# A change to a kernel

A Trainium2 kernel in Tile for eight cores. Each change is traced through the code before it is run; then its result is given, and at the end why.

## The inputs

From the reference program:

~~~python
D_MODEL = 2048
BATCH = 1
SEQ = 256
DEPTH = 1
SSM_EXPAND = 2
D_INNER = SSM_EXPAND * D_MODEL
SSM_HEAD_DIM = 64
SSM_HEADS = D_INNER // SSM_HEAD_DIM
SSM_GROUPS = 8
SSM_STATE = 128
SSM_CONV = 4
SSM_CHUNK = 128
SSM_GN = SSM_GROUPS * SSM_STATE
SSM_CONV_DIM = D_INNER + 2 * SSM_GN
ATTN_HEADS = 32
ATTN_KV_HEADS = 4
ATTN_HEAD_DIM = 64
ATTN_GROUP = ATTN_HEADS // ATTN_KV_HEADS
ATTN_WIDTH = ATTN_HEADS * ATTN_HEAD_DIM
KV_WIDTH = ATTN_KV_HEADS * ATTN_HEAD_DIM
WINDOW = 128
N_BRANCH = 2
D_FF = 5632
FFN_CONV = 3
NORM_EPS = 1e-5
IN_SPLITS = (D_INNER, D_INNER + SSM_CONV_DIM, D_INNER + SSM_CONV_DIM + SSM_HEADS,
             D_INNER + SSM_CONV_DIM + SSM_HEADS + ATTN_WIDTH,
             D_INNER + SSM_CONV_DIM + SSM_HEADS + ATTN_WIDTH + KV_WIDTH,
             D_INNER + SSM_CONV_DIM + SSM_HEADS + ATTN_WIDTH + 2 * KV_WIDTH)
IN_PROJ_DIM = D_INNER + SSM_CONV_DIM + SSM_HEADS + ATTN_WIDTH + 2 * KV_WIDTH + N_BRANCH * D_MODEL
def setup_float32(seed: int = 0) -> dict:
    key = jax.random.key(0)
    ks = jax.random.split(key, 20)
    f32 = jnp.float32
    L = DEPTH
    def nrm(k, shape, scale):
        return jax.random.normal(k, shape, f32) * scale
    dt0 = jnp.exp(jax.random.uniform(ks[5], (L, SSM_HEADS), f32, np.log(1e-3), np.log(1e-1)))
    dt_bias = dt0 + jnp.log(-jnp.expm1(-dt0))
    return {
        'x': nrm(ks[0], (BATCH, SEQ, D_MODEL), 1.0),
        'attn_norm_w': 1.0 + nrm(ks[1], (L, D_MODEL), 0.02),
        'w_in': nrm(ks[2], (L, D_MODEL, IN_PROJ_DIM), D_MODEL ** -0.5),
        'ssm_conv_w': nrm(ks[3], (L, SSM_CONV, SSM_CONV_DIM), SSM_CONV ** -0.5),
        'ssm_conv_b': nrm(ks[4], (L, SSM_CONV_DIM), 0.02),
        'dt_bias': dt_bias,
        'a_log': jnp.log(jax.random.uniform(ks[6], (L, SSM_HEADS), f32, 1.0, 16.0)),
        'd_skip': 1.0 + nrm(ks[7], (L, SSM_HEADS), 0.02),
        'ssm_norm_w': 1.0 + nrm(ks[8], (L, D_INNER), 0.02),
        'attn_sinks': nrm(ks[9], (L, ATTN_HEADS), 0.5),
        'w_ssm_out': nrm(ks[10], (L, D_INNER, D_MODEL), D_INNER ** -0.5),
        'w_attn_out': nrm(ks[11], (L, ATTN_WIDTH, D_MODEL), ATTN_WIDTH ** -0.5),
        'w_o': nrm(ks[12], (L, D_MODEL, D_MODEL), D_MODEL ** -0.5),
        'ffn_norm_w': 1.0 + nrm(ks[13], (L, D_MODEL), 0.02),
        'w_ffn_in': nrm(ks[14], (L, D_MODEL, 2 * D_FF), D_MODEL ** -0.5),
        'ffn_conv_w': nrm(ks[15], (L, FFN_CONV, D_FF), FFN_CONV ** -0.5),
        'ffn_conv_b': nrm(ks[16], (L, D_FF), 0.02),
        'w_ffn_out': nrm(ks[17], (L, D_FF, D_MODEL), D_FF ** -0.5),
        'final_norm_w': 1.0 + nrm(ks[18], (D_MODEL,), 0.02),
    }
def setup_float32(seed=0):
    import zlib
    import numpy as np
    out = dict(_drawn_inputs(seed))
    spreads = {}
    factors = {'attn_norm_w': 3.119,
     'ssm_conv_b': 3.874,
     'd_skip': 64.0,
     'ssm_norm_w': 5.382,
     'attn_sinks': 12.249,
     'ffn_norm_w': 3.886,
     'ffn_conv_b': 5.672,
     'final_norm_w': 8.07}
    for name, (base, spread) in spreads.items():
        noise = np.random.default_rng([zlib.crc32(name.encode()), seed]).standard_normal(out[name].shape)
        drawn = base * np.exp(spread * noise) if base else spread * noise
        out[name] = __import__('jax').numpy.asarray(drawn.astype(out[name].dtype))
    for name, factor in factors.items():
        out[name] = (out[name] * factor).astype(out[name].dtype)
    return out
def setup_inputs():
    return {k: jnp.asarray(v).astype(jnp.bfloat16) for k, v in setup_float32(0).items()}
~~~

## The kernel

This version passes the check below. Parts that the changes do not touch are left out, as marked.

~~~python
import ml_dtypes
import numpy as np
import concourse.bass as bass
from concourse import mybir
BF = mybir.dt.bfloat16
F32 = mybir.dt.float32
ALU = mybir.AluOpType
ACT = mybir.ActivationFunctionType
AX = mybir.AxisListType
G8 = [list(range(8))]
EPS = 1e-5
BIG = 1.0e30
# ... lines 13 to 15 left out
HP = 264
def input_shard_spec():
    return {}
def kernel(tc, ins, outs):
    nc = tc.nc
    V, S, P, PE, SY = nc.vector, nc.scalar, nc.gpsimd, nc.tensor, nc.sync
    pid = nc.partition_id()
    x = ins["x"][0]
    w_in = ins["w_in"][0]
# ... lines 25 to 29 left out
    with fpool as fp, wpool as wp, apool as ap, pspool as ps, man:
        def mm(shape, dt=F32):
            return ps.tile(shape, dt, tag="mm", bufs=4, name="mm")
        def aux(shape, dt=F32):
            return ps.tile(shape, dt, tag="aux", bufs=4, name="aux")
        at_all = fp.tile([128, 8, 2, 256], BF, name="at_all")
        y_all = [fp.tile([128, 8, 4, 128], BF, name=f"y_all{m}") for m in range(2)]
        mx_all = [fp.tile([128, 8, 2, 128], BF, name=f"mx_all{m}") for m in range(2)]
        h_all = [y_all[m][:].rearrange("p r a b -> p (r a b)")[:, 0:8 * HP].rearrange("p (r a) -> p r a", r=8) for m in range(2)]
        rs_in = [at_all[:].rearrange("p r a b -> p (r a b)")[:, bass.ts(m, 2048)] for m in range(2)]
        fin = [mx_all[m][:].rearrange("p r a b -> p r (a b)") for m in range(2)]
        res_in = [fp.tile([128, 256], BF, name=f"res_in{m}") for m in range(2)]
        shared = [at_all] + y_all + mx_all + res_in
        with tc.collective(replica_groups=G8, shared_outs=[t[:] for t in shared], sems=13) as cc:
            body(tc, ins, outs, pid, cc, fp, wp, ap, mm, aux, at_all, y_all, mx_all, h_all, rs_in, res_in, fin)
def body(tc, ins, outs, pid, cc, fp, wp, ap, mm, aux, at_all, y_all, mx_all, h_all, rs_in, res_in, fin):
    nc = tc.nc
    V, S, P, PE, SY = nc.vector, nc.scalar, nc.gpsimd, nc.tensor, nc.sync
    x = ins["x"][0]
    w_in = ins["w_in"][0]
    sem = list(cc.sems)
    def gather(dst, src, i, pat):
        inc = cc.remote_dma_broadcast_einops(dst, src, remote_sem=sem[i], repeat=pat)
        cc.wait_inc(sem[i], inc, acquire=[dst])
    def a2a(dst, src, i, pat):
        inc = cc.remote_dma_broadcast_einops(dst, src, remote_sem=sem[i], rearrange=pat)
        cc.wait_inc(sem[i], inc, acquire=[dst])
    ident = fp.tile([128, 128], BF, name="ident")
    P.memset(ident[:], 0.0)
    P.affine_select(out=ident[:], in_=ident[:], pattern=[[-1, 128]], compare_op=ALU.not_equal, fill=1.0, base=0, channel_multiplier=1)
    mh = fp.tile([128, 2], F32, name="mh")
    P.memset(mh[:], -0.5)
    avg = fp.tile([128, 1], BF, name="avg")
    P.memset(avg[:], 1.0 / 2048.0)
    ones32 = fp.tile([128, 128], F32, name="ones32")
    P.memset(ones32[:], 1.0)
    x_tok = fp.tile([128, 2, 2048], BF, tag="xs8", name="x_tok")
    for c in range(4):
        SY.dma_start(out=x_tok[:, :, bass.ts(c, 512)],
# ... lines 69 to 82 stand in the diff
    dist_np = (r128[:, None] - np.arange(256)[None, :] + 128).astype(np.float32)
    dist_np = np.where((dist_np >= 0) & (dist_np < 128), dist_np, np.float32(BIG))
    cf_np = np.concatenate([np.eye(128, dtype=np.float32), dist_np], axis=1).astype(np.float32)
    cbf_np = np.concatenate([le, 1.0 - le, np.where(le > 0, 0.0, -BIG)], axis=1).astype(ml_dtypes.bfloat16)
    sel_np = np.zeros((128, 8, 128), np.float32)
    for r in range(8):
        for t in range(16):
            for b in range(8):
                sel_np[16 * r + t, b, 8 * t + b] = 1.0
    late_np = np.concatenate([2.0 * np.eye(128, dtype=np.float32), sel_np.reshape(128, 1024)], axis=1).astype(ml_dtypes.bfloat16)
    btm_np = (r128[:, None] // 8 == r128[None, :] // 8).astype(np.float32)
    cf = fp.tile([128, 384], F32, name="cf")
    cbf = fp.tile([128, 384], BF, name="cbf")
    identf, dist = cf[:, 0:128], cf[:, 128:384]
    tri, tgt, mneg = cbf[:, 0:128], cbf[:, 128:256], cbf[:, 256:384]
    def unit(shape):
        return wp.tile(shape, BF, tag="wu", bufs=NUNITS, name="wu")
    recent = []
    def wload(out, in_, throttle=2):
        ins_ = SY.dma_start(out=out, in_=in_).ins
        if throttle and len(recent) >= throttle:
            tc.add_manual_dep(ins_, recent[-throttle].name,
                              mybir.DependencyInfo(mybir.DependencyClass.Sync, mybir.DependencyReason.DATA), reason="throttle")
        recent.append(ins_)
    def ld_cols(dst, dram, off, n, throttle=2):
        for k in range(2):
            wload(dst[:, 8 * k:8 * k + 8, :], dram[1024 * k:1024 * k + 1024, bass.ds(off, n)].rearrange("(k p) c -> p k c", p=128), throttle)
    def ld_unit(dram, off, n=256, throttle=2):
        t = unit([128, 16, 256])
        ld_cols(t, dram, off, n, throttle)
        return t
    wx = [ld_unit(w_in, pid * 512 + (4096 + 256 * i), throttle=0) for i in range(2)]
    SY.dma_start(out=cf[:], in_=nc.inline_tensor(cf_np, name="cf_np")[:, :])
    SY.dma_start(out=cbf[:], in_=nc.inline_tensor(cbf_np, name="cbf_np")[:, :])
    wdt = wp.tile([128, 16, 8], BF, name="wdt")
    with nc.allow_non_contiguous_dma(reason="8 dt columns"):
        SY.dma_start(out=wdt[:], in_=w_in[:, bass.ds(pid * 8 + 10240, 8)].rearrange("(k p) c -> p k c", p=128))
    sm = fp.tile([128, 24], BF, name="sm")
    SY.dma_start(out=sm[:, 0:8], in_=ins["dt_bias"][0][bass.ds(pid * 8, 8)].partition_broadcast(128))
    SY.dma_start(out=sm[:, 8:16], in_=ins["a_log"][0][bass.ds(pid * 8, 8)].partition_broadcast(128))
    wbc = unit([128, 16, 256])
    for i in range(2):
        SY.dma_start(out=wbc[:, :, bass.ts(i, 128)], in_=w_in[:, bass.ds(pid * 128 + (8192 + 1024 * i), 128)].rearrange("(k p) c -> p k c", p=128))
    SY.dma_start(out=sm[:, 16:20], in_=ins["attn_sinks"][0][bass.ds(pid * 4, 4)].partition_broadcast(128))
    with nc.allow_non_contiguous_dma(reason="tiny"):
        for hh in range(2):
            SY.dma_start(out=sm[64 * hh:64 * hh + 64, 20:24],
                         in_=ins["d_skip"][0][bass.ds(pid * 8, 8)].rearrange("(j h) -> h j", h=2)[hh].partition_broadcast(64))
    slopes_np = np.exp2(-8.0 / 32 * np.arange(1, 33, dtype=np.float32)).astype(np.float32).reshape(8, 4)
    nsl = fp.tile([128, 4], F32, name="nsl")
    SY.dma_start(out=nsl[:], in_=nc.inline_tensor(-slopes_np, name="negslopes")[bass.ds(pid, 1), :].rearrange("a b -> (a b)").partition_broadcast(128))
    pk_n = ap.tile([6, 128], BF, tag="t1k", bufs=T1, name="pk_n")
    SY.dma_start(out=pk_n[0:4, :], in_=ins["ssm_norm_w"][0][bass.ds(pid * 512, 512)].rearrange("(r p) -> r p", p=128))
    SY.dma_start(out=pk_n[4:6, :], in_=ins["ffn_norm_w"][0][bass.ds(pid * 256, 256)].rearrange("(r p) -> r p", p=128))
    pk_f = ap.tile([4, 704], BF, tag="t2k", bufs=T2, name="pk_f")
    SY.dma_start(out=pk_f[0:3, :], in_=ins["ffn_conv_w"][0][:, bass.ds(pid * 704, 704)])
    SY.dma_start(out=pk_f[3:4, :], in_=ins["ffn_conv_b"][0][bass.ds(pid * 704, 704)].unsqueeze(0))
    wq = ld_unit(w_in, pid * 256 + 10304, throttle=0)
    wkv = wp.tile([128, 16, 128], BF, name="wkv")
    pid2 = pid // 2
    for i in range(2):
        SY.dma_start(out=wkv[:, :, 64 * i:64 * i + 64], in_=w_in[:, bass.ds(pid2 * 64 + (12352 + 256 * i), 64)].rearrange("(k p) c -> p k c", p=128))
    wz = [ld_unit(w_in, pid * 512 + 256 * i, throttle=0) for i in range(2)]
    wg = [ld_unit(w_in, pid * 256 + (12864 + 2048 * i)) for i in range(2)]
    wso = []
    for i in range(2):
        wso.append(ld_unit(ins["w_ssm_out"][0][2048 * i:2048 * i + 2048, :], pid * 256))
# ... lines 150 to 183 stand in the diff
    V.tensor_copy(anw[:], pt[:])
    xT = fp.tile([128, 16, 256], BF, tag="xt8", name="xT")
    for j in range(16):
        p = mm([128, 256], BF)
        for m in range(2):
            PE.transpose(p[:, bass.ts(m, 128)], x_tok[:, m, bass.ts(j, 128)], ident[:])
        if j % 2 == 0:
            V.tensor_scalar(xT[:, j, :], p[:], anw[:, j:j + 1], None, ALU.mult)
        else:
            S.activation(out=xT[:, j, :], in_=p[:], func=ACT.Copy, scale=anw[:, j:j + 1])
    ss = fp.tile([128, 2], F32, name="ss")
    scr_t = ap.tile([128, 2, 2048], BF, tag="j8", name="scr_t")
    S.activation(out=scr_t[:, 0, :], in_=x_tok[:, 0, :], func=ACT.Square, accum_out=ss[:, 0:1])
    V.scalar_tensor_tensor(out=scr_t[:, 1, :], in0=x_tok[:, 1, :], scalar=1.0, in1=x_tok[:, 1, :], op0=ALU.mult, op1=ALU.mult, accum_out=ss[:, 1:2])
    rt = fp.tile([128, 2], F32, name="rt")
    V.tensor_scalar(rt[:], ss[:], 1.0 / 2048.0, EPS, ALU.mult, ALU.add)
    P.tensor_tensor(rt[:], rt[:], mh[:], ALU.pow)
    dg = ap.tile([128, 2, 128], F32, tag="t1k", bufs=T1, name="dg")
    for m in range(2):
        V.tensor_scalar(dg[:, m, :], identf, rt[:, m:m + 1], None, ALU.mult)
    cpr = fp.tile([128, 6, 5], F32, name="cpr")
    pt = aux([128, 6, 8], BF)
    for i in range(6):
        PE.transpose(pt[:, i, 0:5], pk_c[:, bass.ts(i, 128)], ident[0:5, 0:5])
    V.tensor_scalar(cpr[:], pt[:, :, 0:5], 0.5, None, ALU.mult)
    dgw = fp.tile([128, 6, 4, 128], BF, tag="dg6", name="dgw")
    def conv_diag(i):
        for k in range(4):
            V.tensor_scalar(dgw[:, i, k, :], ident[:], cpr[:, i, k:k + 1], None, ALU.mult)
    conv_diag(0)
    conv_diag(1)
    def feat(w, c0, src=None):
        src = xT if src is None else src
        p = mm([128, 256])
        for k in range(16):
# ... lines 219 to 225 stand in the diff
        V.tensor_tensor(pre[:, i, 4:260], p[:], rbc[:], ALU.mult)
    def conv(i):
        q = aux([128, 256])
        for k in range(4):
            PE.matmul(q[:], lhsT=dgw[:, i, k, :], rhs=pre[:, i, 1 + k:257 + k], start=(k == 0), stop=(k == 3))
        hx = ap.tile([128, 256], F32, tag="t1k", bufs=T1, name="hx")
        th = ap.tile([128, 256], F32, tag="t1k", bufs=T1, name="th")
        S.activation(out=th[:], in_=q[:], func=ACT.Tanh, bias=cpr[:, i, 4:5])
        S.activation(out=hx[:], in_=q[:], func=ACT.Identity, bias=cpr[:, i, 4:5])
        V.scalar_tensor_tensor(out=xf[:, i, :], in0=th[:], scalar=1.0, in1=hx[:], op0=ALU.add, op1=ALU.mult)
    p0 = feat(wx[0], 0)
    p1 = feat(wx[0], 128)
    p2 = feat(wx[1], 0)
    prb = aux([128, 256])
    for m in range(2):
        PE.matmul(prb[:, bass.ts(m, 128)], lhsT=ones32[:], rhs=dg[:, m, :], start=True, stop=True)
    S.copy(rbc[:], prb[:])
    evict_pre(0, p0)
    evict_pre(1, p1)
    evict_pre(2, p2)
# ... lines 246 to 258 stand in the diff
            PE.matmul(pdt[:, m, :], lhsT=xT[:, k, bass.ts(m, 128)], rhs=wdt[:, k, :], start=(k == 0), stop=(k == 15))
    smf = fp.tile([128, 24], F32, name="smf")
    V.tensor_copy(smf[:], sm[:])
    ea = fp.tile([128, 8], F32, name="ea")
    S.activation(out=ea[:], in_=smf[:, 8:16], func=ACT.Exp)
    dtx = fp.tile([128, 2, 8], F32, name="dtx")
    for m in range(2):
        V.scalar_tensor_tensor(out=dtx[:, m, :], in0=pdt[:, m, :], scalar=rt[:, m:m + 1], in1=smf[:, 0:8], op0=ALU.mult, op1=ALU.add)
    dta = fp.tile([128, 2, 8], F32, name="dta")
    V.scalar_tensor_tensor(out=dta[:], in0=dtx[:], scalar=-1.0, in1=dtx[:], op0=ALU.mult, op1=ALU.max)
    S.activation(out=dta[:], in_=dta[:], func=ACT.Exp, scale=-1.0)
    S.activation(out=dta[:], in_=dta[:], func=ACT.Ln, bias=1.0)
    evict_pre(4, feat(wbc, 0))
    conv(2)
    dt = fp.tile([128, 2, 8], F32, name="dt")
    V.scalar_tensor_tensor(out=dt[:], in0=dtx[:], scalar=0.0, in1=dta[:], op0=ALU.max, op1=ALU.add)
    nad = fp.tile([128, 2, 8], BF, name="nad")
    ad = fp.tile([128, 2, 8], BF, name="ad")
    for m in range(2):
        V.tensor_tensor(nad[:, m, :], dt[:, m, :], ea[:], ALU.mult)
    V.tensor_scalar(ad[:], nad[:], -1.0, None, ALU.mult)
    adb = fp.tile([128, 512], BF, name="adb")
    P.tensor_copy(adb[:].rearrange("p (h d) -> p h d", d=64), ad[:, 1, :].unsqueeze(2).to_broadcast([128, 8, 64]))
    evict_pre(5, feat(wbc, 128))
    conv(3)
    dgd = fp.tile([128, 4, 128], BF, name="dgd")
    for j in range(4):
        V.tensor_scalar(dgd[:, j, :], ident[:], smf[:, 20 + j:21 + j], None, ALU.mult)
    nrm = fp.tile([128, 6], F32, name="nrm")
    fpr = fp.tile([128, 6, 4], F32, name="fpr")
    pt = aux([128, 8, 8], BF)
    PE.transpose(pt[:, 7, 0:6], pk_n[:], ident[0:6, 0:6])
    for i in range(6):
        n = 128 if i < 5 else 64
        PE.transpose(pt[0:n, i, 0:4], pk_f[:, 128 * i:128 * i + n], ident[0:4, 0:4])
    V.tensor_copy(nrm[:, 0:4], pt[:, 7, 0:4])
    V.tensor_scalar(nrm[:, 4:6], pt[:, 7, 4:6], 0.5, None, ALU.mult)
    V.tensor_copy(fpr[:, 0:5, :], pt[:, 0:5, 0:4])
    V.tensor_copy(fpr[0:64, 5, :], pt[0:64, 5, 0:4])
    qT = fp.tile([128, 2, 256], BF, name="qT")
    def q_tile(i):
        p = feat(wq, 128 * i, xN)
        S.activation(out=qT[:, i, :], in_=p[:], func=ACT.Copy, scale=0.125)
    zs = fp.tile([128, 4, 256], BF, name="zs")
    def z_tile(i):
        p = feat(wz[i // 2], 128 * (i % 2), xN)
        zt = ap.tile([128, 256], F32, tag="t1k", bufs=T1, name="zt")
        S.activation(out=zt[:], in_=p[:], func=ACT.Tanh, scale=0.5)
        V.scalar_tensor_tensor(out=zs[:, i, :], in0=zt[:], scalar=1.0, in1=p[:], op0=ALU.add, op1=ALU.mult)
    gth = fp.tile([128, 4, 256], BF, name="gth")
    def g_tile(i):
        p = feat(wg[i // 2], 128 * (i % 2), xN)
        S.activation(out=gth[:, i, :], in_=p[:], func=ACT.Tanh, scale=0.5)
    lgt = ap.tile([128, 4, 384], F32, tag="j8", name="lgt")
    at_mine = fp.tile([128, 2, 256], BF, name="at_mine")
    prs, dens = [], []
# ... lines 315 to 325 stand in the diff
        mx = ap.tile([128, 4], F32, name=f"mx{qb}")
        V.tensor_reduce(mx[:], lg, AX.X, ALU.max)
        nm = ap.tile([128, 4], F32, name=f"nm{qb}")
        V.tensor_tensor(nm[:], mx[:], smf[:, 16:20], ALU.max)
        sk = ap.tile([128, 4], F32, name=f"sk{qb}")
        V.tensor_tensor(sk[:], smf[:, 16:20], nm[:], ALU.subtract)
        V.tensor_scalar(nm[:], nm[:], -1.0, None, ALU.mult)
        S.activation(out=sk[:], in_=sk[:], func=ACT.Exp)
        pr = ap.tile([128, 4, nk], BF, tag="t2k", bufs=T2, name=f"pr{qb}")
        den = ap.tile([128, 4], F32, name=f"den{qb}")
        for h in range(4):
            S.activation(out=pr[:, h, :], in_=lg[:, h, :], func=ACT.Exp, bias=nm[:, h:h + 1], accum_out=den[:, h:h + 1])
        prs.append(pr)
        dens.append((den, sk))
    def softmax_b(qb):
        nk = 128 if qb == 0 else 256
        pr, (den, sk) = prs[qb], dens[qb]
        V.tensor_tensor(den[:], den[:], sk[:], ALU.add)
        V.reciprocal(den[:], den[:])
        V.tensor_tensor(pr[:], pr[:], den[:].unsqueeze(2).to_broadcast([128, 4, nk]), ALU.mult)
    def pv_T(qb):
        pTs = []
        for b in range(qb + 1):
            pT = aux([128, 4, 128], BF)
            for h in range(4):
                PE.transpose(pT[:, h, :], prs[qb][:, h, bass.ts(b, 128)], ident[:])
            pTs_b = ap.tile([128, 4, 128], BF, tag="t2k", bufs=T2, name=f"pT{qb}{b}")
            S.copy(pTs_b[:], pT[:])
            pTs.append(pTs_b)
        return pTs
    def pv(qb, pTs):
        po = aux([128, 2, 128])
        for hh in range(2):
            for b in range(qb + 1):
                PE.matmul(po[64 * hh:64 * hh + 64, :, :], lhsT=vtok[:, b, :],
                          rhs=pTs[b][:].rearrange("p (j e) l -> p e j l", e=2)[:, hh],
                          start=(b == 0), stop=(b == qb))
        V.tensor_copy(at_mine[:, :, bass.ts(qb, 128)], po[:])
    y_mine = [fp.tile([128, 4, 128], BF, name=f"y_mine{m}") for m in range(2)]
    ygs = [ap.tile([128, 4, 128], F32, tag="t2k", bufs=T2, name=f"yg{m}") for m in range(2)]
    sqs = [ap.tile([128, 4, 128], BF, tag="t1k", bufs=T1, name=f"sq{m}") for m in range(2)]
    def y_stat(m):
        pss = aux([128, 1])
        for j in range(4):
            PE.matmul(pss[:], lhsT=sqs[m][:, j, :], rhs=avg[:], start=(j == 0), stop=(j == 3))
        return rstd_diag(pss[:], 0.5)
    def rstd_diag(ms, scale):
        st = ap.tile([128, 1], F32, tag="st", bufs=2, name="st")
        V.tensor_scalar(st[:], ms, EPS, None, ALU.add)
        P.tensor_tensor(st[:], st[:], mh[:, 0:1], ALU.pow)
        dgh = ap.tile([128, 128], F32, tag="t1k", bufs=T1, name="dgh")
        V.tensor_scalar(dgh[:], identf, st[:], scale, ALU.mult, ALU.mult)
        return dgh
    def spread(dgh):
        pr2 = aux([128, 128])
        PE.matmul(pr2[:], lhsT=ones32[:], rhs=dgh[:], start=True, stop=True)
        rh = ap.tile([128, 128], F32, tag="rh", bufs=2, name="rh")
        S.copy(rh[:], pr2[:])
        return rh
    ygw = [ap.tile([128, 4, 128], BF, tag="t1k", bufs=T1, name=f"ygw{m}") for m in range(2)]
    def y_weight(m):
        for j in range(4):
            S.activation(out=ygw[m][:, j, :], in_=ygs[m][:, j, :], func=ACT.Copy, scale=nrm[:, j:j + 1])
    def y_out(m, dgh):
# ... lines 390 to 405 stand in the diff
    S.activation(out=dst8[:], in_=pa[:], func=ACT.Exp)
    Ls = [ap.tile([128, 8, 128], BF, tag="t2k", bufs=T2, name=f"L{m}") for m in range(2)]
    Ms = [ap.tile([128, 8, 128], BF, tag="t2k", bufs=T2, name=f"M{m}") for m in range(2)]
    def decay(m, hf):
        pg = aux([128, 4, 128])
        PE.matmul(pg[:], lhsT=ident[:], rhs=mneg.unsqueeze(1).to_broadcast([128, 4, 128]), start=True, stop=True, skip_group_check=True)
        PE.matmul(pg[:], lhsT=tri, rhs=nad[:, m, bass.ts(hf, 4)].unsqueeze(2).to_broadcast([128, 4, 128]), start=False, stop=True, skip_group_check=True)
        for h4 in range(4):
            h = hf * 4 + h4
            PE.matmul(pg[:, h4, :], lhsT=ad[:, m, h:h + 1].to_broadcast([128, 128]), rhs=tri, start=False, stop=True, skip_group_check=True)
        S.activation(out=Ls[m][:, bass.ts(hf, 4), :], in_=pg[:], func=ACT.Exp)
    cbT = fp.tile([128, 3, 128], BF, name="cbT")
    pcb = aux([128, 3, 128])
    for i, (sb, lb) in enumerate(((0, 0), (1, 1), (0, 1))):
        PE.matmul(pcb[:, i, :], lhsT=xf[:, 4, bass.ts(sb, 128)], rhs=xf[:, 5, bass.ts(lb, 128)], start=True, stop=True, skip_group_check=True)
    V.tensor_copy(cbT[:], pcb[:])
    def m_mult(m, hf):
        V.tensor_tensor(Ms[m][:, bass.ts(hf, 4), :], Ls[m][:, bass.ts(hf, 4), :], cbT[:, m, :].unsqueeze(1).to_broadcast([128, 4, 128]), ALU.mult)
    def y_diag(m):
        py = aux([128, 4, 128])
        for j in range(4):
            PE.matmul(py[:, j, :], lhsT=dgd[:, j, :], rhs=xf[:, j, bass.ts(m, 128)], start=(j == 0), stop=True, skip_group_check=True)
        for j in range(4):
            for hh in range(2):
# ... lines 430 to 462 stand in the diff
    pe1 = aux([128, 4, 128])
    for j in range(4):
        PE.matmul(pcr[:, j, :], lhsT=xs[:, 2 * j:2 * j + 2, :], rhs=cbT[:, 2, :], start=True, stop=True, skip_group_check=True)
        PE.matmul(pe1[:, j, :], lhsT=adb[:, bass.ts(j, 128)], rhs=tri, start=True, stop=True, skip_group_check=True)
    e1 = ap.tile([128, 4, 128], F32, tag="t2k", bufs=T2, name="e1")
    S.activation(out=e1[:], in_=pe1[:], func=ACT.Exp)
# ... lines 469 to 498 stand in the diff
        t1s, t2s = [None] * 2, [None] * 2
        def att(f):
            pA = mm([128, 128])
            for k in range(16):
                PE.matmul(pA[:], lhsT=wat[:, k, bass.ts(f, 128)], rhs=at_all[:, k // 2, k % 2, bass.ts(m, 128)], start=(k == 0), stop=(k == 15))
            t1s[f] = t1k("t1")
            V.scalar_tensor_tensor(out=t1s[f][:], in0=gth[:, 2 + f, bass.ts(m, 128)], scalar=1.0, in1=pA[:], op0=ALU.add, op1=ALU.mult)
# ... lines 506 to 512 stand in the diff
        for f in range(2):
            first(f)
        for f in range(2):
            second(f)
            V.tensor_tensor(mxm[:, f, :], t1s[f][:], t2s[f][:], ALU.add)
        gather(mx_all[m][:], mxm[:], 3 + m, "R p a b -> S p R a b")
# ... lines 519 to 524 stand in the diff
        pq = aux([128, 1])
        sq2s = []
        for f in range(2):
            pO = mm([128, 128])
            PE.matmul(pO[:], lhsT=x_own[:, m, bass.ts(f, 128)], rhs=ident2, start=True, stop=False)
            for k in range(16):
                PE.matmul(pO[:], lhsT=wo[:, k, bass.ts(f, 128)], rhs=mx_all[m][:, k // 2, k % 2, :], start=False, stop=(k == 15))
            sq2 = t1k("sq2", (128, 128), BF)
            S.activation(out=sq2[:], in_=pO[:], func=ACT.Square, scale=0.5)
            V.tensor_scalar(hm[:, bass.ts(f, 128)], pO[:], nrm[:, 4 + f:5 + f], None, ALU.mult)
            S.activation(out=hb16[:, f, :], in_=pO[:], func=ACT.Copy, scale=0.5)
            sq2s.append(sq2)
        for f in range(2):
            PE.matmul(pq[:], lhsT=sq2s[f][:], rhs=avg[:], start=(f == 0), stop=(f == 1))
        V.tensor_copy(hm[:, 256:257], pq[:])
        V.tensor_tensor(hm[:, 257:258], pq[:], hm[:, 256:257], ALU.subtract)
        gather(h_all[m], hm[:], 5 + m, "R p a -> S p R a")
        rms.append(hb16)
    def send_res(m):
        ptk = aux([128, 2, 128], BF)
        for f in range(2):
            PE.transpose(ptk[:, f, :], rms[m][:, f, :], ident[:])
        res_mine = t1k("res_mine", (128, 256), BF)
        V.tensor_copy(res_mine[:], ptk[:].rearrange("p a b -> p (a b)"))
# ... lines 549 to 554 stand in the diff
    hT = [gh[:, 1, m] for m in range(2)]
# ... lines 556 to 562 stand in the diff
        V.tensor_reduce(s8[:], h_all[m][:, :, 256:258], AX.XY, ALU.add)
        return rstd_diag(s8[:], 1.0)
# ... lines 565 to 587 stand in the diff
        for c in range(4):
            p = mm([128, 512])
            for k in range(6):
                lo = 0 if k < 5 else 64
                PE.matmul(p[:], lhsT=hT[m][lo:128, k, :], rhs=wfo[k // 2][lo:128, k % 2, bass.ts(c, 512)], start=(k == 0), stop=(k == 5))
            if c % 2 == 0:
                V.tensor_copy(part[:, bass.ts(c, 512)], p[:])
            else:
                S.copy(part[:, bass.ts(c, 512)], p[:])
            if c % 2 == 1 and m == 1:
                h = c // 2
                a2a(rs_in[m][:, bass.ts(h, 1024)], part[:, bass.ts(h, 1024)], 10 + 2 * h, "R (S t) c -> S (R t) c")
        if m == 0:
            a2a(rs_in[m], part, 9, "R (S t) c -> S (R t) c")
    def finish(m):
        po = aux([128, 256])
        for b in range(8):
            PE.matmul(po[:], lhsT=sel[:, b, :], rhs=rs_in[m][:, bass.ts(b, 256)], start=(b == 0), stop=(b == 7))
        h2 = t1k("h2", (128, 256))
        V.tensor_tensor(h2[:], po[:], res_in[m][:], ALU.add)
        sc = t1k("sc", (128, 256))
        s1 = ap.tile([128, 1], F32, name="s1", bufs=2)
        S.activation(out=sc[:], in_=h2[:], func=ACT.Square, accum_out=s1[:])
        p1 = aux([128, 1])
        PE.matmul(p1[:], lhsT=btm[:], rhs=s1[:], start=True, stop=True)
        r1 = ap.tile([128, 1], F32, name="r1", bufs=2)
        V.tensor_scalar(r1[:], p1[:], 1.0 / 2048.0, EPS, ALU.mult, ALU.add)
        P.tensor_tensor(r1[:], r1[:], mh[:, 0:1], ALU.pow)
        fo = t1k("fo", (128, 256), BF)
        V.scalar_tensor_tensor(out=fo[:], in0=h2[:], scalar=r1[:], in1=fw[:], op0=ALU.mult, op1=ALU.mult)
        gather(fin[m], fo[:], 8 if m == 0 else 11, "R p a -> S p R a")
# ... lines 619 to 638 stand in the diff
    finish(1)
~~~

## The check

Each version is built for the chip and then run in the instruction-level simulator with its race detector on. The run must end, and the outputs must be finite and agree with the reference within bounds. A version can fail by a data race, a semaphore race, a deadlock, NaN or inf, wrong values, a read of memory that it has not written, or a refusal by the build. The simulator fills memory that was never written with NaN and refuses most reads of bytes that still belong to an earlier tile. Tile gives a tile its slot at its first write; tiles of one tag take their slots in the order in which the code first writes them, while other ready work may be reordered; a deadlock over slots is found when the kernel is built. The race detector takes semaphore waits and drains, with what follows from them, as order. Queue order serves between TensorE's matmuls and transposes, except in the row-tile case below; on another engine it does not order a compute instruction's write after an earlier compute instruction's read, whatever the distance. It also counts as data races, when nothing orders them, two engines on one PSUM bank and 32-partition quadrant, reads included; two matmuls from different row tiles of one tiling mode into one bank and quadrant; and two Pool instructions in which different Q7 cores both read or both write the same 16 partitions, the cores being counted from each operand's start partition. A wait on an engine's compute instruction covers its earlier compute instructions. Most reads of SBUF or PSUM bytes last written under another tensor's name are refused, padding included.

## Change 1, to the kernel above

~~~diff
--- before.py
+++ after.py
@@ -69,14 +69,16 @@
                      in_=x[:, bass.ts(c, 512)].rearrange("(m p) c -> p m c", p=128))
     pk_a = ap.tile([16, 128], BF, tag="t1k", bufs=T1, name="pk_a")
     S.dma_start(out=pk_a[:], in_=ins["attn_norm_w"][0].rearrange("(r p) -> r p", p=128))
+    tbl = fp.tile([128, 2], F32, name="tbl")
+    S.activation(out=tbl[:], in_=mh[:], func=ACT.Tanh)
     cw = ins["ssm_conv_w"][0]
     cb = ins["ssm_conv_b"][0]
     pk_c = ap.tile([5, 768], BF, tag="t2k", bufs=T2, name="pk_c")
-    S.dma_start(out=pk_c[0:4, 0:512], in_=cw[:, bass.ds(pid * 512, 512)])
-    S.dma_start(out=pk_c[0:4, 512:768].rearrange("k (b n) -> k b n", b=2),
+    P.dma_start(out=pk_c[0:4, 0:512], in_=cw[:, bass.ds(pid * 512, 512)])
+    P.dma_start(out=pk_c[0:4, 512:768].rearrange("k (b n) -> k b n", b=2),
                 in_=cw[:, 4096:6144].rearrange("k (b n) -> k b n", b=2)[:, :, bass.ds(pid * 128, 128)])
-    S.dma_start(out=pk_c[4:5, 0:512], in_=cb[bass.ds(pid * 512, 512)].unsqueeze(0))
-    S.dma_start(out=pk_c[4:5, 512:768].rearrange("k (b n) -> k b n", b=2),
+    P.dma_start(out=pk_c[4:5, 0:512], in_=cb[bass.ds(pid * 512, 512)].unsqueeze(0))
+    P.dma_start(out=pk_c[4:5, 512:768].rearrange("k (b n) -> k b n", b=2),
                 in_=cb[4096:6144].rearrange("(k b n) -> k b n", k=1, b=2)[:, :, bass.ds(pid * 128, 128)])
     r128 = np.arange(128)
     le = (r128[:, None] <= r128[None, :]).astype(np.float32)
@@ -150,34 +152,46 @@
     wat = ld_unit(ins["w_attn_out"][0], pid * 256)
     x_own = fp.tile([128, 2, 256], BF, name="x_own")
     SY.dma_start(out=x_own[:], in_=x[:, bass.ds(pid * 256, 256)].rearrange("(m p) c -> p m c", p=128))
-    late = fp.tile([128, 1152], BF, name="late")
-    SY.dma_start(out=late[:], in_=nc.inline_tensor(late_np, name="late_np")[:, :])
-    ident2, sel = late[:, 0:128], late[:, 128:1152].rearrange("p (b c) -> p b c", b=8)
     btm = fp.tile([128, 128], F32, name="btm")
     SY.dma_start(out=btm[:], in_=nc.inline_tensor(btm_np, name="btm_np")[:, :])
     fw = fp.tile([128, 256], BF, name="fw")
     SY.dma_start(out=fw[:], in_=ins["final_norm_w"].rearrange("(b c) -> b c", b=8).unsqueeze(0).to_broadcast([16, 8, 256]))
     wo = ld_unit(ins["w_o"][0], pid * 256)
     wfi = ins["w_ffn_in"][0]
-    fg = [ld_unit(wfi, pid * 704 + 256 * i) for i in range(2)]
-    tt = unit([128, 16, 256])
-    for (o, off, n) in ((0, 512, 128), (128, 640, 64), (192, 5632 + 640, 64)):
-        wload(tt[:, :, o:o + n], wfi[:, bass.ds(pid * 704 + off, n)].rearrange("(k p) c -> p k c", p=128))
-    fg.append(tt)
-    fv = [ld_unit(wfi, pid * 704 + (5632 + 256 * i)) for i in range(2)]
-    tt = unit([128, 16, 256])
-    wload(tt[:, :, 0:128], wfi[:, bass.ds(pid * 704 + (5632 + 512), 128)].rearrange("(k p) c -> p k c", p=128))
-    fv.append(tt)
-    wfo = []
     wfo_d = ins["w_ffn_out"][0]
-    for i in range(3):
-        t = unit([128, 2, 2048])
-        wload(t[:, 0, :], wfo_d[bass.ds(pid * 704 + 256 * i, 128), :])
-        if i < 2:
-            wload(t[:, 1, :], wfo_d[bass.ds(pid * 704 + (256 * i + 128), 128), :])
-        else:
-            wload(t[64:128, 1, :], wfo_d[bass.ds(pid * 704 + 640, 64), :])
-        wfo.append(t)
+    pending = []
+    def later(dst, src):
+        pending.append((dst, src))
+    def issue(n, after=None):
+        for _ in range(min(n, len(pending))):
+            dst, src = pending.pop(0)
+            wload(dst, src)
+            if after is not None:
+                tc.add_manual_dep(recent[-1], after.ins.name,
+                                  mybir.DependencyInfo(mybir.DependencyClass.Sync, mybir.DependencyReason.DATA), reason="gate")
+    def later_cols(t, o, off, n):
+        for k in range(2):
+            later(t[:, 8 * k:8 * k + 8, o:o + n], wfi[1024 * k:1024 * k + 1024, bass.ds(pid * 704 + off, n)].rearrange("(k p) c -> p k c", p=128))
+    fg = [unit([128, 16, 256]) for _ in range(3)]
+    fv = [unit([128, 16, 256]) for _ in range(3)]
+    wfo = [unit([128, 2, 2048]) for _ in range(3)]
+    later_cols(fg[0], 0, 0, 256)
+    later_cols(fg[1], 0, 256, 256)
+    later_cols(fg[2], 0, 512, 128)
+    for (o, off) in ((128, 640), (192, 5632 + 640)):
+        later(fg[2][:, :, o:o + 64], wfi[:, bass.ds(pid * 704 + off, 64)].rearrange("(k p) c -> p k c", p=128))
+    later_cols(fv[0], 0, 5632, 256)
+    later_cols(fv[1], 0, 5632 + 256, 256)
+    later_cols(fv[2], 0, 5632 + 512, 128)
+    for i in range(5):
+        later(wfo[i // 2][:, i % 2, :], wfo_d[bass.ds(pid * 704 + 128 * i, 128), :])
+    later(wfo[2][64:128, 1, :], wfo_d[bass.ds(pid * 704 + 640, 64), :])
+    issue(6)
+    def warm(n):
+        t = aux([128, 4, 128])
+        for _ in range(n):
+            PE.matmul(t[:], lhsT=ident[:], rhs=ident[:].unsqueeze(1).to_broadcast([128, 4, 128]), start=True, stop=True, skip_group_check=True)
+    warm(4)
     anw = fp.tile([128, 16], F32, name="anw")
     pt = aux([128, 16], BF)
     PE.transpose(pt[:], pk_a[:], ident[0:16, 0:16])
@@ -219,7 +233,7 @@
             PE.matmul(p[:], lhsT=w[:, k, c0:c0 + 128], rhs=src[:, k, :], start=(k == 0), stop=(k == 15))
         return p
     xf = fp.tile([128, 6, 256], BF, name="xf")
-    pre = fp.tile([128, 6, 260], BF, name="pre")
+    pre = fp.tile([128, 6, 260], BF, tag="pl", name="pre")
     P.memset(pre[:, :, 0:4], 0.0)
     rbc = fp.tile([128, 256], F32, name="rbc")
     def evict_pre(i, p):
@@ -246,13 +260,19 @@
     conv_diag(2)
     conv_diag(3)
     xN = fp.tile([128, 16, 256], BF, tag="xs8", name="xN")
-    for j in range(4):
-        P.tensor_tensor(xN[:, 4 * j:4 * j + 4, :], xT[:, 4 * j:4 * j + 4, :], rbc[:].unsqueeze(1).to_broadcast([128, 4, 256]), ALU.mult)
+    def norm_x(eng, j):
+        eng.tensor_tensor(xN[:, 4 * j:4 * j + 4, :], xT[:, 4 * j:4 * j + 4, :], rbc[:].unsqueeze(1).to_broadcast([128, 4, 256]), ALU.mult)
+    for j in range(3):
+        norm_x(P, j)
+    sd = fp.tile([128, 4, 256], F32, name="sd")
+    for h in range(4):
+        P.tensor_scalar(sd[:, h, :], dist, nsl[:, h:h + 1], None, ALU.mult)
     evict_pre(3, feat(wx[1], 128))
     conv(0)
     conv(1)
     conv_diag(4)
     conv_diag(5)
+    norm_x(V, 3)
     pdt = aux([128, 2, 8])
     for m in range(2):
         for k in range(16):
@@ -315,11 +335,14 @@
     def scores(qb):
         nk = 128 if qb == 0 else 256
         lg = lgt[:, :, 128 * qb:128 * qb + nk]
-        for h in range(4):
-            lo = 64 * (h % 2)
-            psc = aux([128, nk])
-            PE.matmul(psc[:], lhsT=qT[lo:lo + 64, h // 2, bass.ts(qb, 128)], rhs=kT[lo:lo + 64, 0:nk], start=True, stop=True)
-            V.scalar_tensor_tensor(out=lg[:, h, :], in0=dist[:, 256 - nk:256], scalar=nsl[:, h:h + 1], in1=psc[:], op0=ALU.mult, op1=ALU.add)
+        nh = 512 // nk
+        for g in range(4 // nh):
+            psc = aux([128, nh, nk])
+            for h4 in range(nh):
+                h = g * nh + h4
+                lo = 64 * (h % 2)
+                PE.matmul(psc[:, h4, :], lhsT=qT[lo:lo + 64, h // 2, bass.ts(qb, 128)], rhs=kT[lo:lo + 64, 0:nk], start=True, stop=True, skip_group_check=True)
+            V.tensor_tensor(lg[:, g * nh:g * nh + nh, :], psc[:], sd[:, g * nh:g * nh + nh, 256 - nk:256], ALU.add)
     def softmax_a(qb):
         nk = 128 if qb == 0 else 256
         lg = lgt[:, :, 128 * qb:128 * qb + nk]
@@ -390,16 +413,25 @@
         yr = spread(dgh)
         V.tensor_tensor(y_mine[m][:], ygw[m][:], yr[:].unsqueeze(1).to_broadcast([128, 4, 128]), ALU.mult)
         gather(y_all[m][:], y_mine[m][:], 1 + m, "R p a b -> S p R a b")
+    xdt = [fp.tile([128, 8, 64], BF, name=f"xdt{m}") for m in range(2)]
+    def x_tokens(m):
+        px = aux([128, 4, 128], BF)
+        for j in range(4):
+            PE.transpose(px[:, j, :], xf[:, j, bass.ts(m, 128)], ident[:])
+        V.tensor_tensor(xdt[m][:], px[:].rearrange("p j (h d) -> p (j h) d", h=2),
+                        dt[:, m, :].unsqueeze(2).to_broadcast([128, 8, 64]), ALU.mult)
+    q_tile(0)
+    conv(4)
+    x_tokens(0)
+    q_tile(1)
+    conv(5)
+    x_tokens(1)
     kT = fp.tile([128, 256], BF, name="kT")
     vT = ap.tile([128, 256], BF, tag="t1k", bufs=T1, name="vT")
     p = feat(wkv, 0, xN)
     S.copy(kT[0:64, :], p[0:64, :])
     S.copy(kT[64:128, :], p[0:64, :])
     V.tensor_copy(vT[64:128, :], p[64:128, :])
-    conv(4)
-    q_tile(0)
-    conv(5)
-    q_tile(1)
     pa = aux([128, 8])
     PE.matmul(pa[:], lhsT=tgt, rhs=ad[:, 0, :], start=True, stop=True)
     dst8 = fp.tile([128, 8], F32, name="dst8")
@@ -430,33 +462,27 @@
                 h = 2 * j + hh
                 PE.matmul(py[64 * hh:64 * hh + 64, j, :], lhsT=xdt[m][:, h, :], rhs=Ms[m][:, h, :], start=False, stop=True, skip_group_check=True)
         return py
-    z_tile(0)
-    xdt = [fp.tile([128, 8, 64], BF, name=f"xdt{m}") for m in range(2)]
-    for m in range(2):
-        px = aux([128, 4, 128], BF)
-        for j in range(4):
-            PE.transpose(px[:, j, :], xf[:, j, bass.ts(m, 128)], ident[:])
-        V.tensor_tensor(xdt[m][:], px[:].rearrange("p j (h d) -> p (j h) d", h=2),
-                        dt[:, m, :].unsqueeze(2).to_broadcast([128, 8, 64]), ALU.mult)
     xs = fp.tile([128, 8, 64], BF, name="xs")
     P.tensor_tensor(xs[:], xdt[0][:], dst8[:].unsqueeze(2).to_broadcast([128, 8, 64]), ALU.mult)
+    z_tile(0)
     vtok = fp.tile([128, 2, 64], BF, name="vtok")
-    for m in range(2):
-        pt = aux([128, 64], BF)
-        PE.transpose(pt[:], vT[64:128, bass.ts(m, 128)], ident[64:128, 64:128])
-        V.tensor_copy(vtok[:, m, :], pt[:])
+    pt = aux([128, 2, 64], BF)
+    for m in range(2):
+        PE.transpose(pt[:, m, :], vT[64:128, bass.ts(m, 128)], ident[64:128, 64:128])
+    V.tensor_copy(vtok[:], pt[:])
     scores(0)
     decay(0, 0)
     decay(0, 1)
     softmax_a(0)
     z_tile(1)
     scores(1)
+    decay(1, 0)
     m_mult(0, 0)
     m_mult(0, 1)
-    decay(1, 0)
     decay(1, 1)
     softmax_b(0)
     z_tile(2)
+    softmax_a(1)
     m_mult(1, 0)
     m_mult(1, 1)
     pcr = aux([128, 4, 128])
@@ -469,30 +495,33 @@
     yo = ap.tile([128, 4, 128], F32, tag="t2k", bufs=T2, name="yo")
     V.tensor_tensor(yo[:], pcr[:], e1[:], ALU.mult)
     t0 = pv_T(0)
-    softmax_a(1)
     z_tile(3)
     py = y_diag(0)
     V.tensor_tensor(ygs[0][:], py[:], zs[:, :, 0:128], ALU.mult)
     S.activation(out=sqs[0][:], in_=ygs[0][:], func=ACT.Square)
-    y_weight(0)
     py = y_diag(1)
     V.tensor_tensor(yo[:], yo[:], py[:], ALU.add)
     V.tensor_tensor(ygs[1][:], yo[:], zs[:, :, 128:256], ALU.mult)
     S.activation(out=sqs[1][:], in_=ygs[1][:], func=ACT.Square)
+    y_weight(0)
     y_weight(1)
     pv(0, t0)
     g_tile(0)
     d0 = y_stat(0)
     d1 = y_stat(1)
+    g_tile(1)
+    y_out(0, d0)
+    y_out(1, d1)
     softmax_b(1)
-    y_out(0, d0)
-    g_tile(1)
-    y_out(1, d1)
+    g_tile(2)
     t1 = pv_T(1)
-    g_tile(2)
+    g_tile(3)
     pv(1, t1)
     gather(at_all[:], at_mine[:], 0, "R p a b -> S p R a b")
-    g_tile(3)
+    warm(4)
+    late = fp.tile([128, 1152], BF, tag="pl", name="late")
+    SY.dma_start(out=late[:], in_=nc.inline_tensor(late_np, name="late_np")[:, :])
+    ident2, sel = late[:, 0:128], late[:, 128:1152].rearrange("p (b c) -> p b c", b=8)
     t1k = lambda name, shape=(128, 128), d=F32: ap.tile(list(shape), d, tag="t1k", bufs=T1, name=name)
     for m in range(2):
         mxm = t1k("mxm", (128, 2, 128), BF)
@@ -506,7 +535,9 @@
         def ssm(f):
             pS = mm([128, 128])
             for k in range(32):
-                PE.matmul(pS[:], lhsT=wso[k // 16][:, k % 16, bass.ts(f, 128)], rhs=y_all[m][:, k // 4, k % 4, :], start=(k == 0), stop=(k == 31))
+                last = PE.matmul(pS[:], lhsT=wso[k // 16][:, k % 16, bass.ts(f, 128)], rhs=y_all[m][:, k // 4, k % 4, :], start=(k == 0), stop=(k == 31))
+                if f == 0 and k == (31 if m == 0 else 0):
+                    issue(3, last)
             t2s[f] = t1k("t2")
             V.scalar_tensor_tensor(out=t2s[f][:], in0=gth[:, f, bass.ts(m, 128)], scalar=1.0, in1=pS[:], op0=ALU.add, op1=ALU.mult)
         first, second = (ssm, att) if m == 0 else (att, ssm)
@@ -519,6 +550,8 @@
     res_inc = 0
     rms = []
     for m in range(2):
+        if m == 1:
+            warm(5)
         hm = t1k("hm", (128, HP), BF)
         hb16 = t1k("hb16", (128, 2, 128), BF)
         P.memset(hm[:, 256:HP], 0.0)
@@ -549,6 +582,7 @@
         return cc.remote_dma_broadcast_einops(res_in[m][:], res_mine[:], remote_sem=sem[7], rearrange="R (S t) c -> S (t R) c")
     res_inc = send_res(0) + send_res(1)
     cc.wait_inc(sem[7], res_inc, acquire=[r[:] for r in res_in])
+    warm(5)
     gpre = fp.tile([128, 6, 258], F32, tag="xt8", name="gpre")
     P.memset(gpre[:, :, 0:2], 0.0)
     gh = fp.tile([128, 2, 2, 6, 128], BF, tag="dg6", name="gh")
@@ -556,7 +590,9 @@
     def ffn_tile(m, w, c0):
         p = mm([128, 128])
         for k in range(16):
-            PE.matmul(p[:], lhsT=w[:, k, c0:c0 + 128], rhs=h_all[m][:, k // 2, bass.ts(k % 2, 128)], start=(k == 0), stop=(k == 15))
+            last = PE.matmul(p[:], lhsT=w[:, k, c0:c0 + 128], rhs=h_all[m][:, k // 2, bass.ts(k % 2, 128)], start=(k == 0), stop=(k == 15))
+            if k == 0:
+                issue(100, last)
         return p
     def ffn_rstd(m):
         s8 = ap.tile([128, 1], F32, name="s8", bufs=2)
@@ -565,23 +601,27 @@
     def ffn_pre(m, i, p, rh):
         n = 128 if i < 5 else 64
         V.tensor_tensor(gpre[0:n, i, 2 + 128 * m:130 + 128 * m], p[0:n, :], rh[0:n, :], ALU.mult)
-    def ffn_gate(m, i, p, rh):
+    def ffn_conv(m, ii, rh):
         o = 128 * m
-        n = 128 if i < 5 else 64
-        wi = lambda k: fpr[0:n, i, k:k + 1]
-        c1 = t1k("c1")
-        V.tensor_scalar(c1[0:n, :], gpre[0:n, i, 2 + o:130 + o], wi(2), wi(3), ALU.mult, ALU.add)
-        V.scalar_tensor_tensor(out=c1[0:n, :], in0=gpre[0:n, i, 1 + o:129 + o], scalar=wi(1), in1=c1[0:n, :], op0=ALU.mult, op1=ALU.add)
-        V.scalar_tensor_tensor(out=c1[0:n, :], in0=gpre[0:n, i, o:128 + o], scalar=wi(0), in1=c1[0:n, :], op0=ALU.mult, op1=ALU.add)
-        gr = gh[:, 0, m, i, :]
+        cs = []
+        for i in ii:
+            n = 128 if i < 5 else 64
+            c1 = t1k("c1")
+            S.activation(out=c1[0:n, :], in_=gpre[0:n, i, 2 + o:130 + o], func=ACT.Identity, scale=fpr[0:n, i, 2:3], bias=fpr[0:n, i, 3:4])
+            cs.append(c1)
+        for k in (1, 0):
+            for i, c1 in zip(ii, cs):
+                n = 128 if i < 5 else 64
+                V.scalar_tensor_tensor(out=c1[0:n, :], in0=gpre[0:n, i, k + o:128 + k + o], scalar=fpr[0:n, i, k:k + 1], in1=c1[0:n, :], op0=ALU.mult, op1=ALU.add)
+        for i, c1 in zip(ii, cs):
+            n = 128 if i < 5 else 64
+            lo = 0 if i < 5 else 64
+            gr = gh[:, 0, m, i, :]
+            S.activation(out=gr[lo:lo + n, :], in_=c1[0:n, :], func=ACT.Gelu)
+            P.tensor_tensor(gr[lo:lo + n, :], gr[lo:lo + n, :], rh[lo:lo + n, :], ALU.mult)
+    def ffn_hid(m, i, p):
         lo = 0 if i < 5 else 64
-        S.activation(out=gr[lo:lo + n, :], in_=c1[0:n, :], func=ACT.Gelu)
-        P.tensor_tensor(gr[lo:lo + n, :], gr[lo:lo + n, :], rh[lo:lo + n, :], ALU.mult)
-        if i == 5:
-            V.tensor_tensor(hT[m][64:128, 5, :], p[64:128, :], gr[64:128, :], ALU.mult)
-    def ffn_val(m, i):
-        p = ffn_tile(m, fv[i // 2], 128 * (i % 2))
-        V.tensor_tensor(hT[m][:, i, :], p[:], gh[:, 0, m, i, :], ALU.mult)
+        V.tensor_tensor(hT[m][lo:128, i, :], p[lo:128, :], gh[lo:128, 0, m, i, :], ALU.mult)
     partt = ap.tile([128, 2, 2048], BF, tag="j8", name="partt")
     def ffn_out(m):
         part = partt[:, m, :]
@@ -619,20 +659,29 @@
         SY.dma_start(out=outs[0][0, bass.ts(m, 128), :].rearrange("(r t) (b c) -> (t b) r c", r=8, b=8), in_=fin[m])
     for m in range(2):
         d = ffn_rstd(m)
-        ps_ = [ffn_tile(m, fg[i // 2], 128 * (i % 2)) for i in range(3)]
+        gt = lambda i: ffn_tile(m, fg[i // 2], 128 * (i % 2))
+        vt = lambda i: ffn_tile(m, fv[i // 2], 128 * (i % 2))
+        ps_ = [gt(0), gt(1)]
         rh = spread(d)
+        ps_.append(gt(2))
         for i in range(3):
             ffn_pre(m, i, ps_[i], rh)
         if m == 1:
             ffn_out(0)
-        for i in range(3, 6):
-            ps_.append(ffn_tile(m, fg[i // 2], 128 * (i % 2)))
-            ffn_gate(m, i - 3, ps_[i - 3], rh)
-            ffn_pre(m, i, ps_[i], rh)
-        for i in range(3, 6):
-            ffn_gate(m, i, ps_[i], rh)
-        for i in range(5):
-            ffn_val(m, i)
+        p3 = gt(3)
+        ffn_conv(m, (0, 1), rh)
+        ffn_pre(m, 3, p3, rh)
+        p4 = gt(4)
+        ffn_pre(m, 4, p4, rh)
+        ffn_conv(m, (2, 3), rh)
+        p5 = gt(5)
+        ffn_pre(m, 5, p5, rh)
+        p = vt(0)
+        ffn_conv(m, (4, 5), rh)
+        ffn_hid(m, 0, p)
+        for i in range(1, 5):
+            ffn_hid(m, i, vt(i))
+        ffn_hid(m, 5, p5)
         if m == 1:
             finish(0)
     ffn_out(1)
~~~

### Trace

1. The hunks in order.
   - `pk_c` DMAs move from S to P. `tbl` [128,2] F32 is new.
   - `late` leaves its early place. The fg/fv/wfo loads go into `pending`, released by `issue`. `warm` writes an `aux` bank.
   - `pre` takes tag "pl", later shared by `late`.
   - xN: three P blocks and one V block. `sd` [128,4,256] F32 is new.
   - `scores`: one `psc` holds 512//nk heads; the add reads `sd`.
   - `xdt`/`x_tokens` and the q tiles move up. `pt` for vtok becomes one tile. `decay(1, 0)`, `softmax_a(1)`, `y_weight` and the g tiles move.
   - `issue` inside `ssm` and `ffn_tile`. The FFN gate becomes `ffn_conv`/`ffn_hid`.

2. `pk_c`: four DMAs write [0:4,0:512], [0:4,512:768], [4:5,0:512] and [4:5,512:768], so all five rows by 768 columns are written before the transposes. They do not transpose, so the GpSimd queue may issue them. `tbl` reads `mh`, written by `P.memset(mh[:], -0.5)`, and is never read. Nothing here fails.

3. Do the deferred loads cover every read? The entries are fg0 2, fg1 2, fg2 2+2, fv 6 and wfo 6, 20 in all. `issue(6)` takes fg0, fg1 and fg2 columns 0:128. `ssm` at m=0, f=0, k=31 takes three: fg2 128:192, fg2 192:256, fv0 first half. At m=1, k=0 it takes fv0 second half and both halves of fv1. The first `ffn_tile` takes the last 8: fv2 and wfo. `gt(5)` reads fg2 128:256, filled from offsets 640 and 5632+640. The k=5 output matmul reads `wfo[2][64:128, 1, ...]`, which the last entry writes. Every write is traced before its read. First writes follow unit order fg, fv, wfo.

4. Can a gate close a cycle? Each gated load waits for a matmul that does not read that load: `ssm` reads wso, and the first `ffn_tile` reads fg0, issued ungated. `late` precedes all gated loads on SY and needs `pre` released, whose last reader is `conv(5)`, far earlier. The gates do not make a cycle. NUNITS is defined in lines left out.

5. `late` under tag "pl": 1152×2 = 2304 bytes against `pre` 6×260×2 = 3120. The DMA writes all 1152 columns, and `ident2` and `sel` lie inside them, so `pre`'s leftovers are not read. Space grows by roughly 4096 + 8 − 2304, and the total cannot be formed from the printed lines.

6. `warm`: output [128,4,128] F32 is 2 KiB, one bank. Both operands are `ident` on 128 rows, so there is a single full-array row tile, and each matmul starts afresh. Queue order suffices between them.

7. xN: P writes k 0:12, V writes 12:16, disjoint. `sd` reads `dist` and `nsl`, DMA-loaded, in SBUF, all from partition 0. The largest magnitude is 1e30 times a slope below 1, finite. `norm_x(V, 3)` precedes `q_tile(0)`, which reads xN.

8. `scores(0)`: nk=128, nh = 512//128 = 4, one group. `psc = aux([128, 4, 128])` is 4×128×4 = 2048 bytes, exactly one bank. The loop writes `psc[:, h4, :]`:
   - h=0: lo=0, operands `qT[0:64, 0, 0:128]` and `kT[0:64, 0:128]`, K=64, row tile at 0; bytes 0:512.
   - h=1: lo=64, `qT[64:128, 0, ...]`, `kT[64:128, ...]`, row tile at 64; bytes 512:1024.
   - h=2: lo=0, bytes 1024:1536. h=3: lo=64, bytes 1536:2048.

   Each output has M=128, hence all four quadrants.
   `scores(1)`: nk=256, nh=2, two groups. Group 0 holds h=0 (lo=0) and h=1 (lo=64), group 1 holds h=2 and h=3; each pair fills one 2 KiB bank.

9. Does anything order h=0 against h=1? Both are TensorE instructions into disjoint columns of one tile, and no other engine's instruction consumes one before the other. Only queue order lies between them. The Trainium skill's PSUM page says different row tiles may not access one PSUM bank at once, that software must synchronise them, and that such writes in one bank and quadrant raise the collision error. The tensor-engine page describes matmuls on different row groups running concurrently, starts a few ns apart. Same-bank pairs of two TensorE instructions get queue order only from Tile, and the check excepts row tiles from that order.

   The removed code had `psc = aux([128, nk])` inside the head loop, so two row tiles never shared a live bank. Each pair here has the same K=64 and the same M=128, and therefore one tiling mode. This is a data race, repeated in every group.

10. Other mixed-row matmuls for contrast. The vtok transposes both take `vT[64:128, ...]`, one row tile, into one `pt`. `pv` contracts all 128 rows. The FFN output's k=5 uses 64 rows against 128-row matmuls, a different tiling mode. Only `scores` gains the hazard.

11. `start=True` per head clears the bank's bits, but no head accumulates, so data of finished heads stays. The add's shapes agree: [128,nh,nk] with `sd[:, g*nh:..., 256-nk:256]`, and one PSUM input only. Values would be right apart from the race.

12. t2k order now runs L0, pr0, L1, M0, pr1, M1, e1, yo, pT. Before yo, the live tiles are pr0, M0, pr1, M1 and e1, so yo needs a sixth slot. T2 stands in lines left out, so whether that many exist is undecided.

13. FFN. `ffn_conv((0, 1))` reads `gpre[.., k+o : 128+k+o]` for k=1, 0, the former taps, with columns 0:2 zeroed; for m=1, columns 128:130 come from m=0's `ffn_pre`. i=5 uses rows 0:64 for the taps, then Gelu moves them to 64:128. `ffn_hid(5)` reads p5[64:128] and gh[64:128], both written. For i=4 and i=5, Pool reads `rh` from starts 0 and 64, in the same sequence as the removed gate; no printed line adds a wait between them, so this is left as a lesser doubt.

14. Weighing: the row-tile pairs in `scores` hold on every schedule, since no semaphore can lie between them on the printed lines. The t2k count would be a build deadlock if T2 were 5, but that constant is not shown. The forecast is a data race on a PSUM bank, first at `scores(0)`, heads 0 and 1.

Verdict before the run: it fails with a data race (chance of passing: 5 in 100).

### Result

The version failed with a data race.

~~~text
concourse.bass_interp.WorkerRaceCondition: Worker process crashed during simulation: 1 (exit code 1), 2 (exit code 1), 3 (exit code 1), 4 (exit code 1), 5 (exit code 1), 6 (exit code 1), 7 (exit code 1), 8 (exit code 1)
Worker 1 raised bass_rust.PsumBankConflict: PSUM bank conflict (core 0): PE WRITE(aux_732) and the earlier PE WRITE(aux_732) both use PSUM bank 2, partitions 0-31, and nothing orders them: the earlier instruction is PE instruction #564 and engine PE is only synchronized with PE instructions through #518. PSUM collision: two Tensor Engine matmuls from different row tiles (stationary operands at SBUF partitions 0 and 64, tiling mode 64x128) write the same PSUM bank quadrant (partitions 0-127 and 0-127) without ordering. The PE array runs different row tiles of one tiling mode concurrently; on tr [cut]
Prior Instruction I-733 :  PE Matmult out=[dt.float32@aux_732_set:[[512, 128], [1, 128]]] in=[dt.bfloat16@kT_669_set:[[256, 64], [1, 128]], dt.bfloat16@qT_586_set:[[512, 64], [1, 128]]] start_tensor_calc=True stop_tensor_calc=True tile_size=(64, 128) tile_position=(0, 0) ldweights=False  layer=timed_kernel
Current Instruction I-734 :  PE Matmult out=[dt.float32@aux_732_set+128:[[512, 128], [1, 128]]] in=[dt.bfloat16@kT_669_set+16384:[[256, 64], [1, 128]], dt.bfloat16@qT_586_set+32768:[[512, 64], [1, 128]]] start_tensor_calc=True stop_tensor_calc=True tile_size=(64, 128) tile_position=(64, 0) ldweights=False  layer=timed_kernel
Prior Instruction Traceback:
File "kernel.py", line 44, in kernel
body(tc, ins, outs, pid, cc, fp, wp, ap, mm, aux, at_all, y_all, mx_all, h_all, rs_in, res_in, fin)
File "kernel.py", line 473, in body
scores(0)
File "kernel.py", line 344, in scores
PE.matmul(psc[:, h4, :], lhsT=qT[lo:lo + 64, h // 2, bass.ts(qb, 128)], rhs=kT[lo:lo
~~~

## Trying a fix

Step 9 found it: I-733 and I-734 are heads 0 and 1 of `scores(0)`, stationary operands at partitions 0 and 64, mode 64x128, both writing `aux_732` in bank 2. A repair must give each `psc` heads of one parity; `scores(1)` has the same slip and shares the loop.

~~~diff
--- before.py
+++ after.py
@@ -336,12 +336,12 @@
         nk = 128 if qb == 0 else 256
         lg = lgt[:, :, 128 * qb:128 * qb + nk]
-        nh = 512 // nk
-        for g in range(4 // nh):
-            psc = aux([128, nh, nk])
-            for h4 in range(nh):
-                h = g * nh + h4
-                lo = 64 * (h % 2)
-                PE.matmul(psc[:, h4, :], lhsT=qT[lo:lo + 64, h // 2, bass.ts(qb, 128)], rhs=kT[lo:lo + 64, 0:nk], start=True, stop=True, skip_group_check=True)
-            V.tensor_tensor(lg[:, g * nh:g * nh + nh, :], psc[:], sd[:, g * nh:g * nh + nh, 256 - nk:256], ALU.add)
+        lge = lg.rearrange("p (j e) l -> p e j l", e=2)
+        sde = sd[:, :, 256 - nk:256].rearrange("p (j e) l -> p e j l", e=2)
+        for e in range(2):
+            psc = aux([128, 2, nk])
+            lo = 64 * e
+            for j in range(2):
+                PE.matmul(psc[:, j, :], lhsT=qT[lo:lo + 64, j, bass.ts(qb, 128)], rhs=kT[lo:lo + 64, 0:nk], start=True, stop=True, skip_group_check=True)
+            V.tensor_tensor(lge[:, e], psc[:], sde[:, e], ALU.add)
     def softmax_a(qb):
         nk = 128 if qb == 0 else 256
~~~

Each `psc` now takes heads e and 2+e from one row tile, and the other parity has its own bank. The strided views keep head 2j+e in its place in `lgt` and `sd`. `scores(0)` takes one more `aux` tile, freed by its add, so a slot deadlock is unlikely. The failed run passed the build, so `T2` sufficed there. The Pool reads of `rh` and all later code remain unproven, which is the main risk. Chance of passing: 77 in 100.

The patched version passed the check.

The run confirms that no race, deadlock or wrong value remains under this check, for `scores(0)` and `scores(1)` and for the rest of change 1, which passed with them; the patched version was not run on a chip. The patch cures the fault and adds no wait between heads. It gives up the single four-head add of `scores(0)`: two adds and two `aux` tiles take its place. One parity for each `psc` is not the only repair, as the try's "must" has it: a semaphore order between the matmuls of the two row tiles would also meet the rule.

## Why change 1 failed

The deciding rule stands in the message and on the PSUM page of the Trainium skill: different row tiles of one tiling mode may not write one bank and quadrant at the same time, and software must order them, since TensorE queue order does not. Before the change, `psc = aux([128, nk])` inside the head loop gave each head its own tile, and two live PSUM tiles never share a bank.

A chip would be harmed too: that page gives error 1004 as measured for such writes at four or more fp32 columns per matmul, and these have 128 or 256.

The trace in hindsight. Steps 8 and 9 decided it, and they hold: the row tiles at 0 and 64, the full bank, and queue order not serving between row tiles. Step 12's need for a sixth slot and step 14's build deadlock at five hold only in code order. The transposes of `pv_T(0)` are the last readers of `pr0`, need no t2k slot and do not wait for `yo`, so `pr0` can be released for `yo` and five slots need not deadlock there.

The open doubts, `T2` in step 12 and the Pool reads of `rh` in step 13, rested on left-out lines or unseen waits. The patched version keeps both places and passed, so neither is a fault under this check. `NUNITS` in step 4 and the space total in step 5 also rested on left-out lines; the failing version already got through the build with them.

To carry over. When matmul outputs are packed into one PSUM tile, check the start partition of each matmul's stationary operand: outputs of different row tiles of one tiling mode that share a 32-partition quadrant need separate banks, or a wait or an explicit drain between them.
